# A change to a kernel

A Trainium2 kernel in Tile. Each change is traced through the code before it is run; then its result is given, and at the end why.

## The inputs

From the reference program:

~~~python
D_MODEL = 2048
BATCH = 1
SEQ = 256
DEPTH = 1
GLA_HEADS = 4
GLA_KW = D_MODEL // 2
GLA_VW = D_MODEL
GLA_DK = GLA_KW // GLA_HEADS
GLA_DV = GLA_VW // GLA_HEADS
GATE_RANK = 16
GATE_NORM = 16.0
CHUNK = 64
CONV_W = D_MODEL
CONV_K = 3
FFN_HIDDEN = 4 * D_MODEL
EPS = 1e-6
_WIDTHS = (GLA_KW, GLA_KW, GLA_VW, GLA_VW, GATE_RANK, CONV_W, CONV_W, CONV_W, D_MODEL, D_MODEL)
IN_COLS = GLA_KW * 2 + GLA_VW * 2 + GATE_RANK + CONV_W * 3 + D_MODEL * 2
DEPTH_2 = 2
QBLOCK = 128
N_A_LAYERS = DEPTH_2 // 2
N_B_LAYERS = DEPTH_2 - N_A_LAYERS
EXPAND = 2
W_A = EXPAND * D_MODEL
POOL_WINDOWS = (2, 4, 8, 16)
N_POOL_GROUPS = len(POOL_WINDOWS)
G_A = W_A // N_POOL_GROUPS
N_HEADS = 16
QK_NOPE = 128
QK_ROPE = 64
QK_HEAD = QK_NOPE + QK_ROPE
V_HEAD = 128
KV_LORA = 512
Q_LORA = 512
W_B = N_HEADS * V_HEAD
ROPE_THETA = 10000.0
_drawn_inputs = setup_inputs
def setup_inputs(seed=0):
    out = dict(first_inputs(seed))
    for name, value in second_inputs(seed + 1).items():
        if name != "x":
            out[name + "_2"] = value
    return out
def setup_inputs(seed=0):
    import zlib
    import numpy as np
    out = dict(_drawn_inputs(seed))
    spreads = {}
    factors = {'b_gate': 8.0,
     'g_gla_norm': 8.0,
     'g_ffn': 3.091,
     'a_norm_g_2': 4.479,
     'a_scale_2': 6.388,
     'kv_norm_g_2': 8.0,
     'kv_latent_g_2': 8.0,
     'k_norm_g_2': 8.0,
     'b_norm_g_2': 8.0,
     'b_q_latent_g_2': 8.0,
     'b_q_norm_g_2': 8.0}
    for name, (base, spread) in spreads.items():
        noise = np.random.default_rng([zlib.crc32(name.encode()), seed]).standard_normal(out[name].shape)
        drawn = base * np.exp(spread * noise) if base else spread * noise
        out[name] = jnp.asarray(drawn.astype(out[name].dtype))
    for name, factor in factors.items():
        out[name] = (out[name] * factor).astype(out[name].dtype)
    return out
~~~

## The kernel

This version passes the check below. Parts that the changes do not touch are left out, as marked.

~~~python
import math
from collections import deque
from contextlib import ExitStack
import numpy as np
import concourse.bass as bass
import concourse.tile as tile
from concourse import mybir
from concourse._compat import with_exitstack
F32 = mybir.dt.float32
F32R = mybir.dt.float32r
I32 = mybir.dt.int32
AF = mybir.ActivationFunctionType
ALU = mybir.AluOpType
AX = mybir.AxisListType
P = 128
T = 256
D = 2048
NKB = 4
EPS = 1e-6
GLA_HEADS = 4
N_HEADS = 16
QK_HEAD = 192
WINDOWS = (2, 4, 8, 16)
LEVELS = (1, 2, 4, 8, 16, 32, 64)
NLOOK = 3
NRAW = 3
AHEAD = 4000.0
STAGGER = 2
NSLOT = 33
NROW = 12
VEC = {}
# ... lines 32 to 39 left out
NVEC = _off
MLA = (
# ... lines 42 to 44 left out
INTER = {("q", 0), ("o", 0), ("up", 0), ("down", 0), ("u", 0), ("pout", 0), ("kva", 0), ("bout", 0)}
TOK = ("v", "kvb_v")
def weight_order():
    out = []
    def add(name, groups, kbs=range(NKB)):
        for g in groups:
            out.extend((name, g, kb) for kb in kbs)
# ... lines 52 to 55 left out
    for g in range(4):
        for name in ("cc", "cx", "cb"):
            add(name, [g])
    for g in range(4):
# ... lines 60 to 65 left out
    add("o", range(4))
    for part in range(4):
        add("up", range(4 * part, 4 * part + 4))
        add("down", range(4), range(4 * part, 4 * part + 4))
    for half in range(2):
        for gi in (2 * half, 2 * half + 1):
# ... lines 72 to 78 left out
    for name, g in MLA:
        add(name, [g], range(NKB) if name == "bgate" else [0])
    add("bout", range(4))
    return out
@with_exitstack
def kernel_body(
    ctx: ExitStack,
    tc: tile.TileContext,
    xT: bass.AP,
    vecs: bass.AP,
    pos: bass.AP,
    w_gate_up: bass.AP,
    cmat: bass.AP,
    cmask: bass.AP,
    W: dict,
    outT: bass.AP,
):
    nc = tc.nc
    ctx.enter_context(tc.manual_schedule())
    const = ctx.enter_context(tc.tile_pool(name="const", bufs=1))
    raws = ctx.enter_context(tc.tile_pool(name="raws", bufs=NRAW))
    wsp = ctx.enter_context(tc.tile_pool(name="wsp", bufs=NLOOK + 1))
    spool = ctx.enter_context(tc.tile_pool(name="slots", bufs=1))
    rpool = ctx.enter_context(tc.tile_pool(name="rows", bufs=1))
    dpool = ctx.enter_context(tc.tile_pool(name="dram", bufs=1, space=bass.MemoryType.DRAM))
    ps_pool = ctx.enter_context(tc.tile_pool(name="psum", bufs=1, space=bass.MemoryType.PSUM))
    kept = dpool.tile([P, 4, 4, T], F32, name="kept")
    kfac = dpool.tile([4, 8, P], F32, name="kfac")
    counter = [0]
    def uid(s):
        counter[0] += 1
        return f"{s}_{counter[0]}"
    class Slot:
        def __init__(self, pool, places, prefix, shape, dt, name):
            assert places, f"no place for {name}"
            self.places, self.i = places, places.popleft()
            self.t = pool.tile(list(shape), dt, tag=f"{prefix}{self.i}", name=uid(name))
        def __getitem__(self, k):
            return self.t[k]
        def free(self):
            self.places.append(self.i)
            self.t = None
    big_places, row_places = deque(range(NSLOT)), deque(range(NROW))
    def slot(name, shape=(P, 4, T), dt=F32):
        return Slot(spool, big_places, "slot", shape, dt, name)
    def row(name, dt=F32):
        return Slot(rpool, row_places, "row", (P, T), dt, name)
    psum_places = {"main": deque(range(3)), "misc": deque(range(2))}
    class Psum:
        def __init__(self, kind, shape):
            self.places = psum_places[kind]
            self.i = self.places.popleft()
            self.t = ps_pool.tile(list(shape), F32, tag=f"{kind}{self.i}", name=uid(kind))
        def __getitem__(self, k):
            return self.t[k]
        def done(self):
            self.places.append(self.i)
    def psum_now(kind, shape):
        need(lambda: psum_places[kind])
        return Psum(kind, shape)
    def psum_later(kind, shape):
        while len(psum_places[kind]) < (1 + state["spare"] if kind == "main" else 1):
            yield 1
        return Psum(kind, shape)
    def wide(r, n=4):
        return r.unsqueeze(1).to_broadcast([r.shape[0], n, r.shape[-1]])
    spent = {"PE": 0.0, "DVE": 0.0, "ACT": 0.0}
    def elems(a):
        return math.prod(a.shape[1:])
    def vec_cost(out, rate=1.0):
        spent["DVE"] += elems(out) / (0.96 * rate) + 90
    def tt(out, a, b, op):
        vec_cost(out)
        nc.vector.tensor_tensor(out, a, b, op)
    def mul(out, a, b):
        tt(out, a, b, ALU.mult)
    def add(out, a, b):
        tt(out, a, b, ALU.add)
    def sub(out, a, b):
        tt(out, a, b, ALU.subtract)
    def stt(out, a, s, b, op0, op1):
        vec_cost(out)
        nc.vector.scalar_tensor_tensor(out, a, s, b, op0, op1)
    def ts(out, a, s1, s2, op0, op1=None):
        vec_cost(out, 2.0)
        if op1 is None:
            nc.vector.tensor_scalar(out, a, s1, None, op0)
        else:
            nc.vector.tensor_scalar(out, a, s1, s2, op0, op1)
    def recip(out, a):
        vec_cost(out, 1.0 / 6.0)
        nc.vector.reciprocal(out, a)
    def vcopy(out, a):
        vec_cost(out)
        nc.vector.tensor_copy(out, a)
    def act(out, a, f, scale=1.0, bias=0.0, **kw):
        spent["ACT"] += elems(out) / 1.2 + 100
        nc.scalar.activation(out, a, f, bias=bias, scale=scale, **kw)
    def mm(out, lhsT, rhs, start, stop):
        n = elems(rhs)
        spent["PE"] += (n / 2.4 if rhs.dtype == F32R else max(n / 0.6, 214.0)) + 2
        nc.tensor.matmul(out, lhsT, rhs, start=start, stop=stop, skip_group_check=True)
# ... lines 181 to 184 left out
    def load_to(b):
        while state["load"] <= min(b, len(order) - 1):
            i = state["load"]
            name, g, kb = order[i]
            r = raws.tile([P, 2048], F32, tag="raw", name=uid("raw"))
# ... lines 190 to 199 left out
    def ensure(u, between=None):
        while state["split"] <= min(u, len(units) - 1):
# ... lines 202 to 207 left out
            wh = wsp.tile(sh, F32R, tag="wh", name=uid("wh"))
            wl = wsp.tile(sh, F32R, tag="wl", name=uid("wl"))
# ... lines 210 to 221 left out
        def __init__(self, gen, delay):
            self.gen, self.wake, self.over = gen, state["unit"] + delay, False
        def step(self):
            try:
                self.wake = state["unit"] + (next(self.gen) or 1)
            except StopIteration:
                self.over = True
                tasks.remove(self)
    def spawn(gen, delay=1):
        t = Task(gen, delay)
        tasks.append(t)
        return t
    def defer(fn):
        def gen():
            fn()
            return
            yield
        return spawn(gen())
    def force():
        assert tasks
        for t in list(tasks):
            t.step()
    def need(cond):
        for _ in range(1000):
            if cond():
                return
            force()
        raise RuntimeError([t.gen.__name__ + ":" + str(t.gen.gi_frame.f_lineno) for t in tasks])
    def drain():
        need(lambda: not tasks)
    def next_unit(name, g, kb):
        u = state["unit"]
        assert order[units[u][0]] == (name, g, kb), (order[units[u][0]], name, g, kb)
        ensure(u + NLOOK - 1)
        return split_at.pop(u)
    def end_unit():
        state["unit"] += 1
        ensure(state["unit"] + NLOOK - 1)
        for e in ("DVE", "ACT"):
            spent[e] = max(spent[e], spent["PE"] - 1000.0)
        for t in list(tasks):
            if max(spent["DVE"], spent["ACT"]) > spent["PE"] + AHEAD:
                break
            if t.wake <= state["unit"]:
                t.step()
    class Out:
        def __init__(self, left, make):
            self.left, self.make, self.s = left, make, None
        def put(self, fn):
            if self.s is None:
                self.s = self.make()
            fn(self.s)
            self.left -= 1
        def take(self):
            assert self.left == 0
            return self.s
        @property
        def t(self):
            return self.take().t
        def done(self):
            self.s.free()
    def group(name, g, rhs, kbs=range(NKB), into=None):
# ... lines 284 to 304 left out
        acc = {}
# ... lines 306 to 322 left out
                def fold(ps=ps, sb=sb):
                    fs = slice(2 * sb, 2 * sb + 2)
                    if into is None:
                        out.put(lambda s: fold_parts(s[:, fs, :], ps))
                    else:
                        out.put(lambda s: into(ps, fs))
                    ps.done()
# ... lines 330 to 334 left out
    def fold_parts(dst, ps):
        act(dst, ps[:, :, 1, :], AF.Copy)
        add(dst, ps[:, :, 0, :], dst)
    def group_tok(name, g, rhs, kbs=range(NKB)):
        ps = psum_now("main", (P, 2, 512))
        kbs = list(kbs)
        for i, kb in enumerate(kbs):
# ... lines 342 to 355 left out
        ps = psum_now("misc", (P, 1, 2, T))
# ... lines 357 to 365 left out
        def fold():
            out.put(lambda r: fold_parts(r.t.unsqueeze(1), ps))
            ps.done()
        defer(fold)
        return out
    class Pair:
        def __init__(self, n):
            self.s, self.ready = [None] * n, [False] * n
        def __call__(self, i):
            need(lambda: self.ready[i])
            return self.s[i]
        def alloc(self, i):
            self.s[i] = [slot("part", (P, 2, 2, T), F32R) for _ in range(2)]
        def halves(self, i):
            return [(slice(2 * a, 2 * a + 2), s[:, :, 0, :], s.t.bitcast(F32)[:, :, 0, :], s[:, :, 1, :])
                    for a, s in enumerate(self.s[i])]
        def put(self, i, src):
            self.alloc(i)
            for js, hi, hi32, lo in self.halves(i):
                act(hi, src[:, js, :], AF.Copy)
                sub(lo, src[:, js, :], hi32)
            self.ready[i] = True
        def put_scaled(self, i, src, cols, js=range(4)):
            if js[0] == 0:
                self.alloc(i)
            hv = self.halves(i)
            for j in js:
                act(hv[j // 2][1][:, j % 2, :], src[:, j, :], AF.Copy, scale=cols(j))
            for j in js:
                _, _, hi32, lo = hv[j // 2]
                stt(lo[:, j % 2, :], src[:, j, :], cols(j), hi32[:, j % 2, :], ALU.mult, ALU.subtract)
            self.ready[i] = js[-1] == 3
        def free(self):
            for pair in self.s:
                for s in pair:
                    s.free()
    class SumSq:
        def __init__(self):
            self.acc, self.n = None, 0
        def square(self, src, cols=None):
            t = slot("sq")
            if cols is None:
                act(t.t, src, AF.Square)
            else:
                for j in range(4):
                    act(t[:, j, :], src[:, j, :], AF.Square, scale=cols(j))
            return t
        def take(self, t):
            if self.acc is None:
                self.acc = t
            else:
                add(self.acc.t, self.acc.t, t.t)
                t.free()
            self.n += 1
        def add(self, src, cols=None):
            self.take(self.square(src, cols))
        def fold(self):
            a = self.acc
            add(a[:, 0:2, :], a[:, 0:2, :], a[:, 2:4, :])
            add(a[:, 0, :], a[:, 0, :], a[:, 1, :])
            return a[:, 0, :]
        def free(self):
            self.acc.free()
    def small(name, shape):
        return const.tile(list(shape), F32, name=uid(name))
    def rstd_steps(out, m, mean_plus_eps):
        mean_plus_eps()
        act(out, m, AF.Sqrt)
        yield 1
        recip(out, out)
        mul(m, m, out)
        mul(m, m, out)
        ts(m, m, -0.5, 1.5, ALU.mult, ALU.add)
        mul(out, out, m)
    def spread(out, c):
        dg = row("dg")
        for t in range(2):
            ts(dg[:, t * P:(t + 1) * P], ident, c[:, t:t + 1], None, ALU.mult)
        yield 2
        ps = yield from psum_later("misc", (P, T))
        mm(ps.t, ones, dg.t, True, True)
        dg.free()
        yield 1
        vcopy(out.t, ps.t)
        ps.done()
    def token_sums(ss):
        tot = ss.fold()
        yield 3
        ps = yield from psum_later("misc", (P, 2))
        for t in range(2):
            mm(ps[:, t:t + 1], tot[:, t * P:(t + 1) * P], one_col, t == 0, t == 1)
        ss.free()
        yield 1
        return ps
    def rms_steps(ss, n, out, c):
        ps = yield from token_sums(ss)
        m = small("m", (P, 2))
        yield from rstd_steps(c, m, lambda: ts(m, ps.t, 1.0 / n, EPS, ALU.mult, ALU.add))
        ps.done()
        if out is not None:
            yield from spread(out, c)
    def gate_steps(ps, r, f, dst=None, key=None):
        s = ps.take()
        if dst is not None:
            dst[key] = s
        mul(s.t, s.t, wide(r()))
        yield 1
        act(s.t, s.t, f)
    ones = const.tile([P, P], F32, name="ones")
    nc.gpsimd.memset(ones, 1.0)
    warm = const.tile([P, 1], F32, name="warm")
    act(warm, ones[:, 0:1], AF.Copy)
    xs = [slot("x") for _ in range(4)]
    vec = const.tile([P, NVEC], F32, name="vec")
    nc.sync.dma_start(out=vec, in_=vecs)
    nc.sync.dma_start(out=xs[0][:, 0:2], in_=xT[:, 0, 0:2])
    for g in range(1, 4):
        load_to(g - 1)
        nc.sync.dma_start(out=xs[g].t, in_=xT[:, g])
    cm = const.tile([P, 3, P], F32, name="cm")
    nc.sync.dma_start(out=cm, in_=cmat[:, 0:3 * P])
    ident, rot, ind = cm[:, 0, :], cm[:, 1, :], cm[:, 2, 0:2]
    invf = cm[:, 2, 2:3]
    reset = const.tile([P, T], F32, name="reset")
    nc.sync.dma_start(out=reset, in_=cmat[:, 3 * P:3 * P + T])
    eps = const.tile([P, 1], F32, name="eps")
    nc.gpsimd.memset(eps, EPS)
    one_col = ones[:, 0:1]
    def col(name, i=0):
        return vec[:, VEC[name][0] + i:VEC[name][0] + i + 1]
    def cols(name, i=0):
        return lambda j: col(name, i + j)
    rows = {}
    def get(name):
        return lambda: rows[name].t
    h = Pair(4)
    ss = SumSq()
    h.put_scaled(0, xs[0].t, cols("g_mix"), range(2))
    ensure(0, lambda: h.put_scaled(0, xs[0].t, cols("g_mix"), range(2, 4)))
    ensure(1)
    h.put_scaled(1, xs[1].t, cols("g_mix", 4))
    def first_norm():
        for g in range(2, 4):
            h.put_scaled(g, xs[g].t, cols("g_mix", 4 * g))
            yield 1
        for g in range(4):
            ss.add(xs[g].t)
            xs[g].free()
            yield 1
        r, c = row("R"), small("Rc", (P, 2))
        yield from rms_steps(ss, D, r, c)
        rows["R"], rows["R16"], rows["R2"], rows["Rc"] = r, row("R16"), row("R2"), c
        ts(rows["R16"].t, r.t, 1.0 / 16.0, None, ALU.mult)
        mul(rows["R2"].t, r.t, r.t)
    spawn(first_norm())
    cum, qs, ks, vs = [None] * 2, [None] * 2, [None] * 2, []
    def qk_evac(ps, dst, g, rname):
        while rname not in rows:
            yield 1
        s = ps.take()
        mul(s.t, s.t, wide(rows[rname].t))
        dst[g] = s
    for g in range(2):
        spawn(qk_evac(group("q", g, h), qs, g, "R16"))
    def decay(ps_lr):
        wg = slot("wg", (P, 1024))
        nc.scalar.dma_start(out=wg[0:16, :], in_=w_gate_up)
        lr = ps_lr.take()
        mul(lr[0:16, :], lr[0:16, :], rows["R"][0:16, :])
        yield 1
        for hf in range(2):
            z = yield from psum_later("main", (P, 4, T))
            for j in range(4):
                n = 4 * hf + j
                mm(z[:, j, :], wg[0:16, n * P:(n + 1) * P], lr[0:16, :], j % 2 == 0, True)
            yield 1
            ls, e = slot("ls"), slot("e")
            for j in range(4):
                act(ls[:, j, :], z[:, j, :], AF.Identity, bias=col("b_gate", 4 * hf + j))
            z.done()
            act(e.t, ls.t, AF.Abs)
            act(e.t, e.t, AF.Exp, scale=-1.0)
            act(e.t, e.t, AF.Ln, bias=one_col)
            yield 2
            stt(ls.t, ls.t, 0.0, e.t, ALU.min, ALU.subtract)
            c = slot("cum")
            for j in range(4):
                nc.vector.tensor_tensor_scan(c[:, j, :], reset, ls[:, j, :], 0.0, ALU.mult, ALU.add)
# ... lines 554 to 562 left out
    ST = []
    def gla():
# ... lines 565 to 573 left out
        def halves(a, lv):
            if lv == 8:
                return a[:, :, 0:P], a[:, :, P:T]
            v = a.rearrange("p j (g s m) -> p (j g) s m", s=2, m=LEVELS[lv - 1])
            return v[:, :, 0, :], v[:, :, 1, :]
# ... lines 579 to 591 left out
        def factors(lv, hf):
            zl, zr = halves(made[lv, hf].t, lv)
            mul(zl, zl, halves(ks[hf].t, lv)[0])
            mul(zr, zr, halves(qs[hf].t, lv)[1])
        def score(lv, hf):
# ... lines 597 to 602 left out
            for blk in range(1 if lv == 8 else 2):
                bs = slice(blk * P, (blk + 1) * P)
                for hd in range(2):
                    for j in range(2):
# ... lines 607 to 609 left out
                        elif lv == 8:
                            rhs = b[:, n, P:T]
                        else:
                            rhs = b[:, n, bs].rearrange("p (g s m) -> p g s m", s=2, m=LEVELS[lv - 1])[:, :, 1, :]
                        mm(ps[:, 2 * blk + hd, :], a[:, n, bs], rhs, first, j == 1)
                        first = False
            if lv:
                made.pop((lv, hf)).free()
        def keep(lv, hf):
# ... lines 619 to 622 left out
            elif lv == 8:
                vcopy(out[:, 4:6, :], ps[:, 0:2, :])
            else:
                m = LEVELS[lv - 1]
                for i in range(4):
                    r = lambda a: a.rearrange("p (g s m) -> p g s m", s=2, m=m)[:, :, 1, :]
                    nc.vector.copy_predicated(r(out[:, i, :]), r(mask[:, lv, :]),
                                              ps[:, i, :].rearrange("p (g m) -> p g m", m=m))
            ps.done()
        work = [(lv, hf) for lv in range(9) for hf in range(2)]
        for i in range(len(work) + 2):
# ... lines 634 to 648 left out
    def gla_out():
        for hd in range(GLA_HEADS):
            st = ST[hd // 2].t
            while len(vs) <= hd:
                yield 1
            po = yield from psum_later("main", (P, 4, T))
            r = hd % 2
            early = st.rearrange("p (b h) t -> p b h t", h=2)[:, 0::2, r, :]
            late = st[:, 2 + r, :]
            for j in range(4):
                js = slice(j * P, (j + 1) * P)
                mm(po[:, j, :], vs[hd][:, 0, js], early, j % 2 == 0, False)
                mm(po[:, j, P:T], vs[hd][:, 1, js], late, False, True)
            vs[hd].free()
            yield 1
            o = slot("o")
            act(o.t, po.t, AF.Copy)
            po.done()
            s2 = SumSq()
            s2.add(o.t)
            yield 1
            ro = row("ro")
            yield from rms_steps(s2, 512, ro, small("rc", (P, 2)))
            mul(o.t, o.t, wide(ro.t))
            ro.free()
            os_[hd] = o
            yield 1
        for a in ST:
            a.free()
    spawn(gla())
    def v_evac(ps, dst, c):
        s = slot("v", (P, 2, 512))
        for t in range(2):
            act(s[:, t, :], ps[:, t, :], AF.Copy, scale=c()[:, t:t + 1])
        ps.done()
        dst.append(s)
    for g in range(4):
        ps = group_tok("v", g, h)
        defer(lambda ps=ps: v_evac(ps, vs, lambda: rows["Rc"]))
    cbu = Pair(4)
    for g in range(4):
        hold = {}
        ps = group("cc", g, h)
        def evac_cc(ps=ps, hold=hold):
            hold["z"] = ps.take()
            mul(hold["z"].t, hold["z"].t, wide(rows["R2"].t))
        defer(evac_cc)
        ps = group("cx", g, h)
        def evac_cx(ps, hold, g):
            z = hold["z"]
            mul(z.t, ps.t, z.t)
            ps.done()
            u = slot("u")
            hold["u"] = u
            for j in range(4):
                act(u[:, j, :], z[:, j, :], AF.Copy, scale=col("conv", 32 + 4 * g + j))
            yield 1
            for t in (1, 0):
                for j in range(4):
                    d = 2 - t
                    stt(u[:, j, d:], z[:, j, :-d], col("conv", 16 * t + 4 * g + j), u[:, j, d:], ALU.mult, ALU.add)
                yield 1
            mul(u.t, u.t, wide(rows["R"].t))
            z.free()
        spawn(evac_cx(ps, hold, g))
        ps = group("cb", g, h)
        def evac_cb(ps, hold, g):
            u = hold["u"]
            mul(u.t, ps.t, u.t)
            ps.done()
            yield 1
            cbu.put(g, u.t)
            u.free()
# ... lines 722 to 724 left out
        ps = group("gb", g, h)
        gt = {}
        spawn(gate_steps(ps, get("R"), AF.Sigmoid, gt, 0))
        ps = group("conv_out", g, cbu)
        def evac_yb(ps=ps, g=g, gt=gt):
            m = ps.take()
            mul(m.t, m.t, gt[0].t)
            gt[0].free()
            merged[g] = m
# ... lines 734 to 736 left out
    for g in range(4):
        ps = group("r", g, h)
        def evac_r(ps, g):
            s = ps.take()
            yield from gate_steps(ps, get("R"), AF.Silu)
            yield 1
            while os_[g] is None:
                yield 1
            mul(s.t, s.t, os_[g].t)
            os_[g].free()
            op.put_scaled(g, s.t, cols("g_gla"))
            s.free()
        spawn(evac_r(ps, g))
    mg = Pair(4)
    for g in range(4):
        ps = group("ga", g, h)
# ... lines 753 to 755 left out
        spawn(gate_steps(ps, get("R"), AF.Sigmoid, gt, 0))
        ps = group("gla_out", g, op)
        def evac_ya(ps, g, gt):
            s = gt[0]
            mul(s.t, ps.t, s.t)
            ps.done()
            add(merged[g].t, merged[g].t, s.t)
            s.free()
            yield 1
            mg.put(g, merged[g].t)
            merged[g].free()
        spawn(evac_ya(ps, g, gt))
    op.free()
    need(lambda: all(mg.ready[:3]))
    for n in ("R16", "R2"):
        rows.pop(n).free()
    xs = [slot("x") for _ in range(4)]
    for g in range(4):
        nc.sync.dma_start(out=xs[g].t, in_=xT[:, g])
    h2 = Pair(4)
    ss = SumSq()
    def residual(g):
        def into(ps, fs):
            for part in range(2):
                add(xs[g][:, fs, :], ps[:, :, part, :], xs[g][:, fs, :])
        return into
    def to_ffn(ps, g):
        ps.take()
        yield 1
        h2.put_scaled(g, xs[g].t, cols("g_ffn", 4 * g))
        sq = ss.square(xs[g].t)
        yield 1
        ss.take(sq)
        if g == 3:
            yield from rms_steps(ss, D, rows["Rf"], small("Rfc", (P, 2)))
            rows["Rffn"] = rows["Rf"]
    rows["Rf"] = row("Rf")
    for g in range(4):
        spawn(to_ffn(group("o", g, mg, into=residual(g)), g))
    mg.free()
    rows.pop("R").free()
    gfa = const.tile([P, 16], F32, name="gfa")
    mul(gfa, vec[:, VEC["g_final"][0]:VEC["g_final"][0] + 16], vec[:, VEC["a_norm"][0]:VEC["a_norm"][0] + 16])
    hp = Pair(4)
    ssx, ssg = SumSq(), SumSq()
    def up_evac(ps, g, hid):
        while "Rffn" not in rows:
            yield 1
        e = ps.take()
        stt(e.t, e.t, 0.0, wide(rows["Rffn"].t), ALU.max, ALU.mult)
        hid.alloc(g)
        hv = hid.halves(g)
        for js, hi, _, _ in hv:
            act(hi, e[:, js, :], AF.Square)
        yield 1
        mul(e.t, e.t, e.t)
        for js, _, hi32, lo in hv:
            sub(lo, e[:, js, :], hi32)
        hid.ready[g] = True
        e.free()
    def down_evac(ps, g, last):
        ps.take()
        if not last:
            return
        yield 1
        hp.put_scaled(g, xs[g].t, lambda j: gfa[:, 4 * g + j:4 * g + j + 1])
        yield 1
        ssx.add(xs[g].t)
        yield 1
        ssg.add(xs[g].t, cols("g_final", 4 * g))
        if g == 3:
            spawn(two_norms())
    def two_norms():
        r1, r2 = row("R1"), row("R12")
        c1, c2, m = (small("c", (P, 2)) for _ in range(3))
        ps = yield from token_sums(ssg)
        yield from rms_steps(ssx, D, None, c1)
        def mean():
            mul(m, ps.t, c1)
            mul(m, m, c1)
            ts(m, m, 1.0 / D, EPS, ALU.mult, ALU.add)
        yield from rstd_steps(c2, m, mean)
        ps.done()
        mul(c2, c2, c1)
        yield from spread(r2, c2)
        rows["R12"] = r2
        yield from spread(r1, c1)
        for g in range(4):
            yield 2
            for j in range(4):
                stt(xs[g][:, j, :], xs[g][:, j, :], col("g_final", 4 * g + j), r1.t, ALU.mult, ALU.mult)
        r1.free()
    for part in range(4):
        hid = Pair(4)
        for g in range(4):
            spawn(up_evac(group("up", 4 * part + g, h2), g, hid))
        if part == 3:
            h2.free()
        for g in range(4):
            ps = group("down", g, hid, range(4 * part, 4 * part + 4), residual(g))
            spawn(down_evac(ps, g, part == 3))
        hid.free()
    rows.pop("Rffn").free()
    hkv, hb = Pair(4), Pair(4)
    ss3 = SumSq()
    def out_evac(ps, g, last):
        ps.take()
        if not last:
            return
        yield 1
        hkv.put_scaled(g, xs[g].t, cols("kv_norm", 4 * g))
        yield 1
        sq = ss3.square(xs[g].t)
        nc.sync.dma_start(out=kept[:, g], in_=xs[g].t)
        yield 1
        ss3.take(sq)
        hb.put_scaled(g, xs[g].t, cols("b_norm", 4 * g))
        xs[g].free()
        if g == 3:
            r = row("R3")
            yield from rms_steps(ss3, D, r, small("R3c", (P, 2)))
            rows["R3"] = r
    def pool_evac(ps, gi, n, pooled):
        while "R12" not in rows:
            yield 1
        u = ps.take()
        mul(u.t, u.t, wide(rows["R12"].t))
        cur, d = u, 1
        while d < WINDOWS[gi]:
            nx = slot("s")
            nc.gpsimd.tensor_copy(nx[:, :, 0:d], cur[:, :, 0:d])
            add(nx[:, :, d:], cur[:, :, d:], cur[:, :, :T - d])
            if cur is not u:
                cur.free()
            cur, d = nx, 2 * d
            yield 1
        mul(cur.t, cur.t, wide(invc[:, gi, :]))
        sub(cur.t, cur.t, u.t)
        u.free()
        yield 1
        pooled.put(n, cur.t)
        cur.free()
    invc = None
    for half in range(2):
        y = Pair(4)
        for gi in (2 * half, 2 * half + 1):
            pooled = Pair(2)
            for n in range(2):
                ps = group("u", 2 * gi + n, hp)
                if invc is None:
                    invc = slot("invc")
                    nc.scalar.dma_start(out=invc.t, in_=cmat[:, 3 * P + T:].rearrange("p (w t) -> p w t", w=4))
                spawn(pool_evac(ps, gi, n, pooled))
# ... lines 909 to 914 left out
            for n in range(2):
                ps = group("pgroup", 2 * gi + n, pooled, range(2))
                def evac_y(ps, n, gi, gs, y):
                    s = gs[n]
                    for j in range(4):
                        stt(s[:, j, :], ps.t[:, j, :], col("a_scale", 8 * gi + 4 * n + j), s[:, j, :],
                            ALU.mult, ALU.mult)
                    ps.done()
                    yield 1
                    y.put(2 * (gi % 2) + n, s.t)
                    s.free()
# ... lines 926 to 933 left out
    rows.pop("R12").free()
    trig = [row("C"), row("S")]
    C, S = trig[0].t, trig[1].t
    def rope_tables():
        posi, ang, n_ = row("posi", I32), row("ang"), row("n")
        nc.scalar.dma_start(out=posi.t, in_=pos)
        yield 2
        vcopy(ang.t, posi.t)
        ts(ang.t, ang.t, invf, None, ALU.mult)
        magic = 12582912.0
        ts(n_.t, ang.t, float(np.float32(1.0 / (2.0 * math.pi))), magic, ALU.mult, ALU.add)
        ts(n_.t, n_.t, magic, None, ALU.subtract)
        left = 2.0 * math.pi
        for _ in range(5):
            e = math.floor(math.log2(left)) - 5
            part = math.floor(left / 2.0**e) * 2.0**e
            left -= part
            stt(ang.t, n_.t, -part, ang.t, ALU.mult, ALU.add)
        stt(ang.t, n_.t, -float(np.float32(left)), ang.t, ALU.mult, ALU.add)
        lim = float(np.nextafter(np.float32(math.pi), np.float32(0.0)))
        ts(ang.t, ang.t, -lim, lim, ALU.max, ALU.min)
        act(S, ang.t, AF.Sin)
        act(C, ang.t, AF.Sin, scale=0.5)
        yield 1
        mul(C, C, C)
        ts(C, C, -2.0, 1.0, ALU.mult, ALU.add)
        for a in (posi, ang, n_):
            a.free()
    rope_task = spawn(rope_tables())
    cl, ql = Pair(1), Pair(1)
    gkq = const.tile([P, 1], F32, name="gkq")
    mul(gkq, col("k_nope"), col("q_nope"))
    def latent(ps, pair, gname, key):
        while "R3" not in rows:
            yield 1
        c = ps.take()
        mul(c.t, c.t, wide(rows["R3"].t))
        yield 1
        pair.put_scaled(0, c.t, cols(gname))
        s = SumSq()
        s.add(c.t)
        c.free()
        yield 1
        r, cc = (row("Rl") if key == "kv" else None), small("Rl", (P, 2))
        yield from rms_steps(s, 512, r, cc)
        rows["R" + key], rows["C" + key] = r, cc
    def rope_rows(out, raw, n):
        ps = yield from psum_later("misc", (P, n, T))
        mm(ps.t, rot, raw, True, True)
        mul(out, raw, wide(C, n))
        yield 1
        t = slot("rt", (P, n, T))
        mul(t.t, ps.t, wide(S, n))
        ps.done()
        add(out, out, t.t)
        t.free()
    kro = row("kro")
    ropesum = small("ropesum", (P, 2))
    def shared_rope_key(ps):
        while "R3" not in rows or not rope_task.over:
            yield 1
        k, kg, sq = ps.take(), row("krg"), row("kr2")
        mul(k.t, k.t, rows["R3"].t)
        act(sq.t, k.t, AF.Square)
        act(kg.t, k.t, AF.Copy, scale=col("k_rope"))
        yield 2
        pk = yield from psum_later("misc", (P, 2))
        for t in range(2):
            mm(pk[:, t:t + 1], sq[:, t * P:(t + 1) * P], ind[:, 0:1], t == 0, True)
        yield 1
        vcopy(ropesum, pk.t)
        pk.done()
        yield from rope_rows(kro.t.unsqueeze(1), kg.t.unsqueeze(1), 1)
        for a in (k, kg, sq):
            a.free()
        rows["kro"] = kro
    spawn(latent(group("kva", 0, hkv), cl, "kv_lat", "kv"))
    spawn(shared_rope_key(narrow("kvr", hkv)))
    hkv.free()
    spawn(latent(group("qa", 0, hb), ql, "q_lat", "q"))
    gates = {}
    def gate_evac(ps, g):
        yield from gate_steps(ps, get("R3"), AF.Silu, gates, g)
    kn, krp, vq = [None] * 4, [None] * 2, []
    def key_steps(g, ps):
        while "Rkv" not in rows or "kro" not in rows:
            yield 1
        k = slot("kn")
        mul(k.t, ps.t, wide(rows["Rkv"].t))
        ps.done()
        sq = slot("sq")
        act(sq.t, k.t, AF.Square)
        yield 2
        pk = yield from psum_later("misc", (P, 4, 2))
        for j in range(4):
            for t in range(2):
                mm(pk[:, j, t:t + 1], sq[:, j, t * P:(t + 1) * P], one_col, t + j == 0, True)
        yield 1
        m, c = small("m", (P, 4, 2)), small("rk", (P, 4, 2))
        def mean():
            tt(m, pk.t, ropesum.unsqueeze(1).to_broadcast([P, 4, 2]), ALU.add)
            ts(m, m, 1.0 / QK_HEAD, EPS, ALU.mult, ALU.add)
        yield from rstd_steps(c, m, mean)
        pk.done()
        yield 2
        pt = yield from psum_later("misc", (8, P))
        nc.tensor.transpose(pt.t, c.rearrange("p j t -> p (j t)"), ident)
        yield 1
        ct = small("ct", (8, P))
        vcopy(ct, pt.t)
        pt.done()
        nc.sync.dma_start(out=kfac[g], in_=ct)
        rk = sq
        nc.sync.dma_start(out=rk.t, in_=kfac[g].rearrange("a b -> (a b)").partition_broadcast(P))
        yield 4
        stt(k.t, k.t, gkq, rk.t, ALU.mult, ALU.mult)
        yield 1
        if krp[g // 2] is None:
            krp[g // 2] = slot("krp")
        for b in range(2):
            bs = slice(64 * b, 64 * b + 64)
            mul(krp[g // 2][bs, 2 * (g % 2):2 * (g % 2) + 2, :], rk[bs, b::2, :],
                kro[bs].unsqueeze(1).to_broadcast([64, 2, T]))
        rk.free()
        kn[g] = k
    qn, qr, qr2 = [None] * 4, [None] * 2, [None] * 2
    qss, qsc = small("qss", (P, 2, 16)), small("qsc", (P, 2, 16))
    def qn_steps(g, ps):
        s = slot("qn")
        act(s.t, ps.t, AF.Copy)
        ps.done()
        sq = slot("sq")
        act(sq.t, s.t, AF.Square)
        yield 1
        while qr2[g // 2] is None:
            yield 1
        for b in range(2):
            bs = slice(64 * b, 64 * b + 64)
            pairs = slice(2 * (g % 2), 2 * (g % 2) + 2)
            add(sq[bs, b::2, :], sq[bs, b::2, :], qr2[g // 2][bs, pairs, :])
        if g % 2 == 1:
            qr2[g // 2].free()
        yield 2
        pq = yield from psum_later("misc", (P, 2, 4))
        for t in range(2):
            for j in range(4):
                mm(pq[:, t, j:j + 1], sq[:, j, t * P:(t + 1) * P], one_col, t + j == 0, True)
        sq.free()
        yield 1
        vcopy(qss[:, :, 4 * g:4 * g + 4], pq.t)
        pq.done()
        qn[g] = s
    def qr_steps(g, ps):
        raw, sq = slot("qraw"), slot("sq")
        act(raw.t, ps.t, AF.Copy, scale=col("q_rope"))
        act(sq.t, ps.t, AF.Square)
        ps.done()
        qr2[g] = sq
        yield 2
        s = slot("qr")
        for b in range(2):
            yield from rope_rows(s[:, 2 * b:2 * b + 2, :], raw[:, 2 * b:2 * b + 2, :], 2)
        raw.free()
        qr[g] = s
    ob = Pair(4)
    begun = {}
    HEAD_AT = (0, 2, 1, 3)
    def attend(hq):
        while None in (qn[hq], kn[hq], qr[hq // 2], krp[hq // 2]):
            yield 1
        while hq and (hq - 1 not in begun or state["unit"] < begun[hq - 1] + STAGGER):
            yield 1
        while len(big_places) < 6:
# ... lines 1107 to 1109 left out
        hs = slice(4 * hq, 4 * hq + 4)
        a, b = qss[:, :, hs], qsc[:, :, hs]
        for t in range(2):
            r = rq[:, t:t + 1]
            ts(qss[:, t, hs], qss[:, t, hs], r, r, ALU.mult, ALU.mult)
        yield from rstd_steps(b, a, lambda: ts(a, a, 1.0 / QK_HEAD, EPS, ALU.mult, ALU.add))
        for t in range(2):
            ts(qsc[:, t, hs], qsc[:, t, hs], rq[:, t:t + 1], QK_HEAD**-0.5, ALU.mult, ALU.mult)
        probs, mxs = [], []
        for blk in range(2):
            w = P * (blk + 1)
            ps = yield from psum_later("main", (P, 4, T))
            qsl = slice(blk * P, (blk + 1) * P)
            for c in range(4):
# ... lines 1124 to 1126 left out
                jr = hd // 2
                mm(ps[:, c, 0:w], qn[hq][:, i, qsl], kn[hq][:, i, 0:w], c % 2 == 0, False)
                mm(ps[:, c, 0:w], qr[jr // 4][bs, jr % 4, qsl], krp[jr // 4][bs, jr % 4, 0:w], False, True)
            yield 1
            s = slot("s")
            probs.append(s)
            act(s[:, :, 0:w], ps[:, :, 0:w], AF.Copy)
            ps.done()
            nc.gpsimd.memset(s[0:64, :, w - 64:w], -1e30)
        qn[hq].free()
        kn[hq].free()
        yield 1
        for blk in range(2):
            w = P * (blk + 1)
            mx = small("mx", (P, 3, 4))
            mxs.append(mx)
            nc.vector.reduce_max(mx[:, 0, :], probs[blk][:, :, 0:w], axis=AX.X)
# ... lines 1144 to 1216 left out
        def out_final(ps, fs, g=g):
            residual(g)(ps, fs)
            (nc.sync, nc.scalar)[fs.start // 2].dma_start(out=outT[:, g, fs], in_=xs[g][:, fs, :])
        group("bout", g, ob, into=out_final)
    drain()
def _blocks(name, w):
    K, N = w.shape
# ... lines 1224 to 1235 left out
def _narrow(w):
    return np.ascontiguousarray(w.reshape(16, P, P).transpose(1, 0, 2)).reshape(1, 1, P, 2048)
def _cols(v):
    return v.reshape(-1, P).T
def _constants():
    f = np.float32
    ident = np.eye(P, dtype=f)
# ... lines 1243 to 1264 left out
def kernel(**inputs):
# ... lines 1266 to 1271 left out
    part = {n: w_in[:, edge[i]:edge[i + 1]] for i, n in enumerate(
        ["q", "k", "v", "r", "lr", "cb", "cc", "cx", "ga", "gb"])}
    w = {n: _blocks(n, v) for n, v in part.items() if n != "lr"}
    w["lr"] = _narrow(np.tile(part["lr"], (1, 8)))
# ... lines 1276 to 1316 left out
    aps = {n: nc.dram_tensor(n, v.shape, mybir.dt.from_np(v.dtype), kind="ExternalInput").ap()
           for n, v in arrays.items()}
    out = nc.dram_tensor("outT", (P, 4, 4, T), F32, kind="ExternalOutput").ap()
# ... lines 1320 to 1327 left out
~~~

## The check

Each version is built for the chip and then run in the instruction-level simulator with its race detector on. The run must end, and the outputs must be finite and agree with the reference within bounds. A version can fail by a data race, a semaphore race, a deadlock, NaN or inf, wrong values, a read of memory that it has not written, or a refusal by the build. The simulator fills memory that was never written with NaN and refuses most reads of bytes that still belong to an earlier tile. Tile gives a tile its slot at its first write; tiles of one tag take their slots in the order in which the code first writes them, while other ready work may be reordered; a deadlock over slots is found when the kernel is built.

## Change 1, to the kernel above

~~~diff
--- before.py
+++ after.py
@@ -103,7 +103,8 @@
     dpool = ctx.enter_context(tc.tile_pool(name="dram", bufs=1, space=bass.MemoryType.DRAM))
     ps_pool = ctx.enter_context(tc.tile_pool(name="psum", bufs=1, space=bass.MemoryType.PSUM))
     kept = dpool.tile([P, 4, 4, T], F32, name="kept")
-    kfac = dpool.tile([4, 8, P], F32, name="kfac")
+    kfac = dpool.tile([4, 4, T], F32, name="kfac")
+    qfac = dpool.tile([4, 4, T], F32, name="qfac")
     counter = [0]
     def uid(s):
         counter[0] += 1
@@ -428,6 +429,13 @@
             self.acc.free()
     def small(name, shape):
         return const.tile(list(shape), F32, name=uid(name))
+    def rstd_row(out, m, t):
+        act(out, m, AF.Ln)
+        act(out, out, AF.Exp, scale=-0.5)
+        yield 1
+        stt(t, m, -0.5, out, ALU.mult, ALU.mult)
+        mul(t, t, out)
+        stt(out, t, 1.5, out, ALU.add, ALU.mult)
     def rstd_steps(out, m, mean_plus_eps):
         mean_plus_eps()
         act(out, m, AF.Sqrt)
@@ -437,33 +445,32 @@
         mul(m, m, out)
         ts(m, m, -0.5, 1.5, ALU.mult, ALU.add)
         mul(out, out, m)
-    def spread(out, c):
-        dg = row("dg")
-        for t in range(2):
-            ts(dg[:, t * P:(t + 1) * P], ident, c[:, t:t + 1], None, ALU.mult)
-        yield 2
-        ps = yield from psum_later("misc", (P, T))
-        mm(ps.t, ones, dg.t, True, True)
-        dg.free()
-        yield 1
-        vcopy(out.t, ps.t)
-        ps.done()
     def token_sums(ss):
         tot = ss.fold()
+        hi, hi32, lo = ss.acc[:, 2, :].bitcast(F32R), ss.acc[:, 2, :], ss.acc[:, 3, :].bitcast(F32R)
+        act(hi, tot, AF.Copy)
+        sub(lo, tot, hi32)
         yield 3
-        ps = yield from psum_later("misc", (P, 2))
-        for t in range(2):
-            mm(ps[:, t:t + 1], tot[:, t * P:(t + 1) * P], one_col, t == 0, t == 1)
+        ps = yield from psum_later("misc", (P, T))
+        mm(ps.t, ones, hi, True, False)
+        mm(ps.t, ones, lo, False, True)
         ss.free()
         yield 1
         return ps
-    def rms_steps(ss, n, out, c):
+    def rms_steps(ss, n, out, c=None):
         ps = yield from token_sums(ss)
-        m = small("m", (P, 2))
-        yield from rstd_steps(c, m, lambda: ts(m, ps.t, 1.0 / n, EPS, ALU.mult, ALU.add))
+        m, t = row("m"), row("t")
+        ts(m.t, ps.t, 1.0 / n, EPS, ALU.mult, ALU.add)
         ps.done()
-        if out is not None:
-            yield from spread(out, c)
+        yield from rstd_row(out.t, m.t, t.t)
+        m.free()
+        t.free()
+        if c is not None:
+            i = uid("col")
+            d = dpool.tile([1, T], F32, name=i)
+            nc.sync.dma_start(out=d, in_=out[0:1, :])
+            with nc.allow_non_contiguous_dma(reason="a column of tokens"):
+                nc.sync.dma_start(out=c, in_=d[0, :].rearrange("(t p) -> p t", p=P))
     def gate_steps(ps, r, f, dst=None, key=None):
         s = ps.take()
         if dst is not None:
@@ -471,10 +478,15 @@
         mul(s.t, s.t, wide(r()))
         yield 1
         act(s.t, s.t, f)
-    ones = const.tile([P, P], F32, name="ones")
-    nc.gpsimd.memset(ones, 1.0)
+    ones = const.tile([P, P], F32R, name="ones")
+    nc.gpsimd.memset(ones.bitcast(F32), 1.0)
+    pick = const.tile([P, 8], F32R, name="pick")
+    nc.gpsimd.memset(pick.bitcast(F32), 0.0)
+    nc.gpsimd.memset(pick.bitcast(F32)[:, 3:4], 1.0)
+    halfs = const.tile([P, 4], F32, name="halfs")
+    nc.gpsimd.memset(halfs, 0.5)
     warm = const.tile([P, 1], F32, name="warm")
-    act(warm, ones[:, 0:1], AF.Copy)
+    act(warm, ones.bitcast(F32)[:, 0:1], AF.Copy)
     xs = [slot("x") for _ in range(4)]
     vec = const.tile([P, NVEC], F32, name="vec")
     nc.sync.dma_start(out=vec, in_=vecs)
@@ -490,7 +502,7 @@
     nc.sync.dma_start(out=reset, in_=cmat[:, 3 * P:3 * P + T])
     eps = const.tile([P, 1], F32, name="eps")
     nc.gpsimd.memset(eps, EPS)
-    one_col = ones[:, 0:1]
+    one_col = ones.bitcast(F32)[:, 0:1]
     def col(name, i=0):
         return vec[:, VEC[name][0] + i:VEC[name][0] + i + 1]
     def cols(name, i=0):
@@ -668,7 +680,7 @@
             s2.add(o.t)
             yield 1
             ro = row("ro")
-            yield from rms_steps(s2, 512, ro, small("rc", (P, 2)))
+            yield from rms_steps(s2, 512, ro)
             mul(o.t, o.t, wide(ro.t))
             ro.free()
             os_[hd] = o
@@ -787,7 +799,7 @@
         yield 1
         ss.take(sq)
         if g == 3:
-            yield from rms_steps(ss, D, rows["Rf"], small("Rfc", (P, 2)))
+            yield from rms_steps(ss, D, rows["Rf"])
             rows["Rffn"] = rows["Rf"]
     rows["Rf"] = row("Rf")
     for g in range(4):
@@ -827,19 +839,18 @@
             spawn(two_norms())
     def two_norms():
         r1, r2 = row("R1"), row("R12")
-        c1, c2, m = (small("c", (P, 2)) for _ in range(3))
         ps = yield from token_sums(ssg)
-        yield from rms_steps(ssx, D, None, c1)
-        def mean():
-            mul(m, ps.t, c1)
-            mul(m, m, c1)
-            ts(m, m, 1.0 / D, EPS, ALU.mult, ALU.add)
-        yield from rstd_steps(c2, m, mean)
+        yield from rms_steps(ssx, D, r1)
+        m, t = row("m"), row("t")
+        stt(m.t, ps.t, 1.0 / D, r1.t, ALU.mult, ALU.mult)
         ps.done()
-        mul(c2, c2, c1)
-        yield from spread(r2, c2)
+        mul(m.t, m.t, r1.t)
+        ts(m.t, m.t, EPS, None, ALU.add)
+        yield from rstd_row(r2.t, m.t, t.t)
+        m.free()
+        t.free()
+        mul(r2.t, r2.t, r1.t)
         rows["R12"] = r2
-        yield from spread(r1, c1)
         for g in range(4):
             yield 2
             for j in range(4):
@@ -873,7 +884,7 @@
         xs[g].free()
         if g == 3:
             r = row("R3")
-            yield from rms_steps(ss3, D, r, small("R3c", (P, 2)))
+            yield from rms_steps(ss3, D, r)
             rows["R3"] = r
     def pool_evac(ps, gi, n, pooled):
         while "R12" not in rows:
@@ -974,9 +985,13 @@
         s.add(c.t)
         c.free()
         yield 1
-        r, cc = (row("Rl") if key == "kv" else None), small("Rl", (P, 2))
+        r, cc = row("Rl"), small("Rl", (P, 2))
         yield from rms_steps(s, 512, r, cc)
-        rows["R" + key], rows["C" + key] = r, cc
+        if key == "kv":
+            rows["Rkv"] = r
+        else:
+            r.free()
+        rows["C" + key] = cc
     def rope_rows(out, raw, n):
         ps = yield from psum_later("misc", (P, n, T))
         mm(ps.t, rot, raw, True, True)
@@ -988,7 +1003,7 @@
         add(out, out, t.t)
         t.free()
     kro = row("kro")
-    ropesum = small("ropesum", (P, 2))
+    ropesum = small("ropesum", (4, T))
     def shared_rope_key(ps):
         while "R3" not in rows or not rope_task.over:
             yield 1
@@ -997,11 +1012,10 @@
         act(sq.t, k.t, AF.Square)
         act(kg.t, k.t, AF.Copy, scale=col("k_rope"))
         yield 2
-        pk = yield from psum_later("misc", (P, 2))
-        for t in range(2):
-            mm(pk[:, t:t + 1], sq[:, t * P:(t + 1) * P], ind[:, 0:1], t == 0, True)
-        yield 1
-        vcopy(ropesum, pk.t)
+        pk = yield from psum_later("misc", (P, T))
+        mm(pk[0:4, :], halfs, sq.t, True, True)
+        yield 1
+        vcopy(ropesum, pk[0:4, :])
         pk.done()
         yield from rope_rows(kro.t.unsqueeze(1), kg.t.unsqueeze(1), 1)
         for a in (k, kg, sq):
@@ -1015,6 +1029,20 @@
     def gate_evac(ps, g):
         yield from gate_steps(ps, get("R3"), AF.Silu, gates, g)
     kn, krp, vq = [None] * 4, [None] * 2, []
+    def head_sums(sq):
+        hl = [slot("part", (P, 2, 2, T), F32R) for _ in range(2)]
+        for i in range(2):
+            act(hl[i][:, :, 0, :], sq[:, 2 * i:2 * i + 2, :], AF.Copy)
+            sub(hl[i][:, :, 1, :], sq[:, 2 * i:2 * i + 2, :], hl[i].t.bitcast(F32)[:, :, 0, :])
+        yield 2
+        ps = yield from psum_later("misc", (P, T))
+        for j in range(4):
+            for part in range(2):
+                mm(ps[0:4, :], pick[:, 3 - j:7 - j], hl[j // 2][:, j % 2, part, :], j + part == 0, j + part == 4)
+        for a in hl:
+            a.free()
+        yield 1
+        return ps
     def key_steps(g, ps):
         while "Rkv" not in rows or "kro" not in rows:
             yield 1
@@ -1023,25 +1051,13 @@
         ps.done()
         sq = slot("sq")
         act(sq.t, k.t, AF.Square)
-        yield 2
-        pk = yield from psum_later("misc", (P, 4, 2))
-        for j in range(4):
-            for t in range(2):
-                mm(pk[:, j, t:t + 1], sq[:, j, t * P:(t + 1) * P], one_col, t + j == 0, True)
-        yield 1
-        m, c = small("m", (P, 4, 2)), small("rk", (P, 4, 2))
-        def mean():
-            tt(m, pk.t, ropesum.unsqueeze(1).to_broadcast([P, 4, 2]), ALU.add)
-            ts(m, m, 1.0 / QK_HEAD, EPS, ALU.mult, ALU.add)
-        yield from rstd_steps(c, m, mean)
+        yield 1
+        pk = yield from head_sums(sq.t)
+        m, t, ct = (small(n, (4, T)) for n in ("m", "t", "ct"))
+        add(m, pk[0:4, :], ropesum)
         pk.done()
-        yield 2
-        pt = yield from psum_later("misc", (8, P))
-        nc.tensor.transpose(pt.t, c.rearrange("p j t -> p (j t)"), ident)
-        yield 1
-        ct = small("ct", (8, P))
-        vcopy(ct, pt.t)
-        pt.done()
+        ts(m, m, 1.0 / QK_HEAD, EPS, ALU.mult, ALU.add)
+        yield from rstd_row(ct, m, t)
         nc.sync.dma_start(out=kfac[g], in_=ct)
         rk = sq
         nc.sync.dma_start(out=rk.t, in_=kfac[g].rearrange("a b -> (a b)").partition_broadcast(P))
@@ -1073,15 +1089,18 @@
             add(sq[bs, b::2, :], sq[bs, b::2, :], qr2[g // 2][bs, pairs, :])
         if g % 2 == 1:
             qr2[g // 2].free()
-        yield 2
-        pq = yield from psum_later("misc", (P, 2, 4))
-        for t in range(2):
-            for j in range(4):
-                mm(pq[:, t, j:j + 1], sq[:, j, t * P:(t + 1) * P], one_col, t + j == 0, True)
+        yield 1
+        pq = yield from head_sums(sq.t)
         sq.free()
-        yield 1
-        vcopy(qss[:, :, 4 * g:4 * g + 4], pq.t)
+        qrow = small("qrow", (4, T))
+        vcopy(qrow, pq[0:4, :])
         pq.done()
+        nc.sync.dma_start(out=qfac[g], in_=qrow)
+        with nc.allow_non_contiguous_dma(reason="columns of tokens"):
+            for t in range(2):
+                nc.sync.dma_start(out=qss[:, t, 4 * g:4 * g + 4],
+                                  in_=qfac[g][:, t * P:(t + 1) * P].rearrange("j p -> p j"))
+        yield 3
         qn[g] = s
     def qr_steps(g, ps):
         raw, sq = slot("qraw"), slot("sq")
~~~

### Trace

1. The diff, in order:
   - `kfac` becomes `[4, 4, T]` in DRAM, and a new DRAM tile `qfac` has the same shape.
   - New `rstd_row` uses Ln, Exp and one Newton step on whole rows.
   - `spread` is removed. `token_sums` uses F32R high and low parts in quarters 2 and 3 of the accumulator slot, with a misc PSUM tile `(P, T)`.
   - `rms_steps` takes rows `m` and `t`, and optionally sends a column through a new DRAM tile `d`.
   - `ones` becomes F32R. `pick` `[P, 8]` and `halfs` `[P, 4]` are new const tiles.
   - Callers of `rms_steps` in `gla_out`, `to_ffn` and `out_evac` drop their small column. `two_norms` works on rows, and the q latent takes a row.
   - `ropesum` becomes `(4, T)`, written from a `halfs` matmul.
   - New `head_sums` takes two slots and one misc bank.
   - `key_steps` allocates `m, t, ct` of `(4, T)`. `qn_steps` allocates `qrow` of `(4, T)` and fills `qss` by DMA.

2. `rstd_row`. With y = exp(-0.5 ln m), the lines give t = -0.5·m·y, then t = -0.5·m·y², then out = (t + 1.5)·y. That is the Newton step for m^-0.5. The inputs include EPS, so Ln sees positive values. The arithmetic is right.

3. `token_sums`. Does the split overwrite data still needed? `fold` adds quarters 2:4 into 0:2, then quarter 1 into 0, so `tot` is quarter 0 and quarters 2 and 3 are dead. `act(hi, tot, AF.Copy)` and `sub(lo, tot, hi32)` write them before `mm(ps.t, ones, hi, True, False)` and `mm(ps.t, ones, lo, False, True)`. Start is set once and the second matmul adds. All 128 output partitions hold the sum, which a row needs. This closes.

4. `two_norms`. `stt(m.t, ps.t, 1.0 / D, r1.t, ...)` gives ps·r1/D; `mul` by r1 and adding EPS reproduce the old `mean()`. There is one PSUM input per instruction. `ps` holds one misc place while `rms_steps(ssx, D, r1)` takes the other, as `psum_places` has two. `r1` is freed only after the last scaling. Values agree.

5. The column path. Who writes `c`? `out[0:1, :]` goes to `d`, and then `d[0, :].rearrange("(t p) -> p t", p=P)` goes to `[P, 2]`, so c[p, t] = out[t·128 + p], the old layout. Both DMAs are on sync. The Trainium skill says one queue does not order two DMAs, so a semaphore is needed; `d` is a pool tile, whose read after write gets one. Three calls pass `c`, each with its own `uid` name.

6. `head_sums`. `pick` is one only in column 3. For j = 0 the slice is 3:7, with the one at local column 0; for j = 2 it is 1:5, with local column 2; for j = 3 it is 0:4, with local column 3. Row j therefore gets head j. Start is true only for j = 0, part = 0; stop only for j = 3, part = 1. Other matmuls add zeros to the other rows. The result is right.

7. The rope sum. `halfs` weights all 128 rows by 0.5 where `ind[:, 0:1]` stood. `kro[bs]` is read for both 64-row halves, consistent with the key lying there twice. The exact packing in `kernel` is left out. Each of four rows gets the same sum, matching `add(m, pk[0:4, :], ropesum)`.

8. Factors through DRAM. `ct` `(4, T)` goes to `kfac[g]`; flattening gives j·256 + t, the layout of `rk` `(P, 4, T)`. For q, `qfac[g][:, t * P:(t + 1) * P]` transposed to `p j` fills `qss[:, t, 4 * g:4 * g + 4]`. Every byte of that slice is written before `qn[g] = s` lets `attend` proceed. These are ordered through tiles.

9. Row places, 12 in all. The busy point is the latents: R3, C, S, kro are 4; k, krg, kr2 add 3; two `Rl` add 2, making 9. The rope key normally ends before the latents take `m` and `t`: then 4 + 2 + 4 = 10. This fits on the usual stepping, though a delayed rope key with both latents in the same step would need 13.

10. SBUF space. `small` is `const.tile(list(shape), F32, name=uid(name))` in a pool with `bufs=1`. Each call has its own name, so each call has its own bytes. A `(4, T)` tile uses four partitions but T·4 = 1024 bytes in each; are those bytes reserved across all partitions? Yes: a tile with few partitions still reserves its free bytes on all 128. Added:
    - `m, t, ct`: 3 × 1024 × 4 groups = 12288.
    - `qrow`: 1024 × 4 = 4096.
    - `ropesum`: 1024 - 8 = 1016.
    - `pick` 32 and `halfs` 16.
    
    Removed: the four old `ct` of 512 bytes = 2048, and some small columns of 8 to 32 bytes, a few hundred bytes. Net growth is about 15 KiB before padding.

11. Is there room? Fixed pools, in bytes per partition:
    - slots: 33 × 4096 = 135168.
    - rows: 12 × 1024 = 12288.
    - raws: 3 × 8192 = 24576.
    - wsp: tags `wh` and `wl`, four buffers each. The shape `sh` is in the left-out part of `ensure`. A full 2048-element block would be 65536, total 237568, above the 224 KiB of a partition, so the passing code cannot use it. The group's fold takes two of four output blocks, `fs = slice(2 * sb, 2 * sb + 2)`, which points to half a block per unit: 1024 elements, 4096 bytes, 8 × 4096 = 32768.
    
    The sum is 204800 bytes, exactly 200 KiB. The Trainium skill puts usable SBUF near 208 KiB after the 16 KiB descriptor scratch, so 8192 bytes remain for all consts.

12. Consts against 8192 bytes. After the change `m, t, ct` alone take 12288; `qrow` 4096, `ropesum` 1024, `cm` 1536, `reset` 1024 and `ones` 512 bring it to 20480, before `vec` and the rest. Total is at least 225280 bytes, or 220 KiB, against 208 KiB. Before the change, the comparable consts (`cm`, `reset`, `ones`, four `ct`) come to 5120 plus `vec` and small columns, which fits. Neither `NSLOT`, `NROW`, `NRAW` nor `NLOOK` is lowered by the diff. The overflow is about 12 KiB, not a rounding matter. Only a quarter-block `sh` would undo it.

13. Remaining places. `ones` is now F32R and is filled through `ones.bitcast(F32)`; 1.0, 0.0 are exact in either form. Whether left-out lines use `ones` with an F32 operand is unseen. `one_col` stays F32 for its printed uses. The two extra slots of `head_sums` take places from `big_places`; the count depends on left-out lines.

14. Weighing. The row arithmetic, the PSUM flags and the DRAM round trips close. The const growth does not: the printed pools plus the half-block weight tiles leave 8 KiB, and the new `(4, T)` tiles need 17 KiB. This is met at allocation, ahead of any run and on every schedule. The forecast is a refusal by the build for lack of SBUF space, the uncertainty being the unseen `sh`.

Verdict before the run: the build refuses it (chance of passing: 17 in 100).

### Result

The version was refused by the build.

~~~text
ValueError: Not enough space for pool "slots" with 132 kb per partition, max_allocated=0 in MemoryType.SB. There was 130 kb per partition left
  Pool allocated at kernel.py:101
  line 1340, in kernel: kernel_body(
~~~

## Trying a fix

Steps 10 to 12 found this fault. The message names the 132 kb pool `slots`, with 130 kb left; the 12 KiB of `rows` come after it. The four sets of `m`, `t`, `ct` and `qrow` take 16 KiB, so they need storage that already exists: the spent `sq`.

~~~diff
--- before.py
+++ after.py
@@ -1054,5 +1054,5 @@
         yield 1
         pk = yield from head_sums(sq.t)
-        m, t, ct = (small(n, (4, T)) for n in ("m", "t", "ct"))
+        m, t, ct = (sq[0:4, i, :] for i in range(3))
         add(m, pk[0:4, :], ropesum)
         pk.done()
@@ -1092,9 +1092,9 @@
         yield 1
         pq = yield from head_sums(sq.t)
-        sq.free()
-        qrow = small("qrow", (4, T))
+        qrow = sq[0:4, 0, :]
         vcopy(qrow, pq[0:4, :])
         pq.done()
         nc.sync.dma_start(out=qfac[g], in_=qrow)
+        sq.free()
         with nc.allow_non_contiguous_dma(reason="columns of tokens"):
             for t in range(2):
~~~

`head_sums` has consumed `sq` before its quarters are reused, and `rk` overwrites them only after `ct` has gone to `kfac`; Tile orders both. No place is added, and no yield falls before the moved `sq.free()`. Sixteen KiB leave the constants, against a shortage of about 14 KiB with `rows` counted, so the margin is likely near 2 KiB. The remaining risk is a fault that the space refusal hid, in the F32R operands, the PSUM sums or the DRAM columns. Chance of passing: 77 in 100.

The patched version was refused by the build.

~~~text
DOES NOT COMPILE: [INTERNAL_ERROR] [NCC_INLA001] Unhandled exception with message: === BIR verification failed ===
Reason: Instruction output is consumed by FP32r matmult I-431 but is not rounded to FP32r
Instruction: I-260
Opcode: Activation
Instruction Source: (Activation: I-260)Source Kernel "kernel:"File "kernel.py",line 177
Output index: 0
Argument AP:
Access Pattern: [[1024,128],[1,1024]]
Offset: 0
Memory Location: {sq_35_259}@SB<0,128992>(128x4096)#Internal DebugInfo: <sq_35_259||[128, 4, 256]>
[cut]
~~~

### A second try, on top of the first

The space fault is gone and another one that it hid now shows: the compiler reports that an output read by FP32r matmult I-431 is not rounded. Its I-260 is an Activation over all 1024 elements of tile `sq_35_259`, from line 177. That is likely `act(t.t, src, AF.Square)`, whose slot becomes `ss.acc`. The change bitcasts quarters 2 and 3 of that F32 slot to F32R in `token_sums`; writing them again rounded does not remove the first, unrounded producer. `ones` and `pick` have the same slip: `memset` fills them through an F32 view. Every FP32r operand needs a tile written only as F32R, as the halves of `Pair` are. A slot suits the sums better than two rows, since step 9 leaves few row places. The message is cut after its first stack lines.

~~~diff
--- before.py
+++ after.py
@@ -448,12 +448,15 @@
     def token_sums(ss):
         tot = ss.fold()
-        hi, hi32, lo = ss.acc[:, 2, :].bitcast(F32R), ss.acc[:, 2, :], ss.acc[:, 3, :].bitcast(F32R)
-        act(hi, tot, AF.Copy)
-        sub(lo, tot, hi32)
+        while not big_places:
+            yield 1
+        hl = slot("hl", (P, 2, T), F32R)
+        act(hl[:, 0, :], tot, AF.Copy)
+        sub(hl[:, 1, :], tot, hl.t.bitcast(F32)[:, 0, :])
+        ss.free()
         yield 3
         ps = yield from psum_later("misc", (P, T))
-        mm(ps.t, ones, hi, True, False)
-        mm(ps.t, ones, lo, False, True)
-        ss.free()
+        mm(ps.t, ones, hl[:, 0, :], True, False)
+        mm(ps.t, ones, hl[:, 1, :], False, True)
+        hl.free()
         yield 1
         return ps
@@ -479,9 +482,11 @@
         yield 1
         act(s.t, s.t, f)
+    unit = const.tile([P, 8], F32, name="unit")
+    nc.gpsimd.memset(unit, 0.0)
+    nc.gpsimd.memset(unit[:, 3:4], 1.0)
     ones = const.tile([P, P], F32R, name="ones")
-    nc.gpsimd.memset(ones.bitcast(F32), 1.0)
+    nc.scalar.activation(ones, unit[:, 3:4].to_broadcast([P, P]), AF.Copy, bias=0.0, scale=1.0)
     pick = const.tile([P, 8], F32R, name="pick")
-    nc.gpsimd.memset(pick.bitcast(F32), 0.0)
-    nc.gpsimd.memset(pick.bitcast(F32)[:, 3:4], 1.0)
+    nc.scalar.activation(pick, unit, AF.Copy, bias=0.0, scale=1.0)
     halfs = const.tile([P, 4], F32, name="halfs")
     nc.gpsimd.memset(halfs, 0.5)
~~~

Each printed FP32r operand of the change now lies in a tile whose every writer has an F32R output. The new slot is held together with the accumulator only within one step, and the loop waits if no place is free, so the later slot count is unchanged. `unit` needs 32 bytes before padding. The risks left are a further refusal by the compiler, for instance over the four-column matmuls, and values or left-out uses of `ones` that no run has yet tested. Chance of passing: 70 in 100.

The patched version passed the check.

The run confirms that both refusals are gone and the check passes; the patched version was not run on a chip. The patch cures the faults and keeps the row arithmetic, at the price of one more slot in `token_sums`, held beside the accumulator only within one step. "`ones` and `pick` have the same slip" is not shown: the message names an Activation. "Needs a tile written only as F32R" is likewise wider than the message, and the hunk with `unit` is not proven necessary.

## Why change 1 failed

The first rule comes from the code and the message. `small` makes a new tile in `const`, a pool with `bufs=1`, under a fresh `uid`, so its bytes are never shared. The earlier kernel was protected by its shapes: four `ct` of 512 bytes and an 8-byte `ropesum`.

The second rule comes from the compiler. An Activation that writes any part of the tile which an FP32r matmul reads must have its output rounded to FP32r. The earlier `token_sums` read its sums as F32, so an F32 Square into `sq` was harmless, and `Pair` wrote its halves as F32R in slots of their own.

The change kept the `sq` tile and read two of its quarters through a bitcast. The rounded writes over those quarters did not satisfy the compiler. Separate storage in `hl` did.

On a chip. The build refuses this version, so no program exists and nothing reaches a chip.

The trace in hindsight. Steps 10 to 12 decided the first refusal, and their sums recount. Step 11 rested on a guess, the half block for the left-out `sh`. The message supports it: with 208 KiB usable, 208 − 24 − 32 − 130 leaves about 22 KiB for `const`, just above the 20 KiB listed before `vec`; a full block would leave less than the 130 kb reported.

Step 3 followed the data in `token_sums` rightly but did not ask whether the tile's earlier F32 write counts as a producer of the FP32r operand. That was the second refusal.

The 13-row case in step 9 was only a possibility. The patched version passed with the rows unchanged, so it was not met there.

To carry over. When a change widens per-call tiles in a pool where every call has its own name, multiply the free bytes by the number of calls, whatever the partition count, and set the sum against the space the fixed pools leave. When a matmul is moved to F32R, look also at the earlier writes of the tile that it reads.
